# A change to a kernel

A Trainium2 kernel in raw Bass. Each change is traced through the code before it is run; then its result is given, and at the end why.

## The inputs

From the reference program:

~~~python
D_MODEL = 1024
BATCH = 1
SEQ = 256
DEPTH = 2
DEC_BATCH = 8
DEC_SEQ = 1
PAST_LEN = 2048
PAGE_SIZE = 128
N_EVEN = (DEPTH + 1) // 2
N_ODD = DEPTH // 2
GLA_HEADS = 4
GLA_DV = D_MODEL // 2 // GLA_HEADS
GLA_DK = GLA_DV // 2
GLA_KW = GLA_HEADS * GLA_DK
GLA_VW = GLA_HEADS * GLA_DV
GLA_GATE_RANK = 16
GLA_TAU = 16.0
GLA_CHUNK = 16
CONV_CH = D_MODEL // 2
CONV_WIDTH = 31
IN0_SIZES = (GLA_KW, GLA_KW, GLA_VW, GLA_VW, GLA_GATE_RANK, 2 * CONV_CH)
IN0_WIDTH = sum(IN0_SIZES)
MIX0_WIDTH = GLA_VW + CONV_CH
POOL_WINDOWS = (2, 4, 8, 16)
POOL_GROUPS = len(POOL_WINDOWS)
POOL_GC = D_MODEL // POOL_GROUPS
POOL_BUF = max(POOL_WINDOWS) - 1
MOE_GROUPS = 4
MOE_EXPERTS = 4
MOE_TOPK = 2
MOE_FF = 512
ALPHA = (2 * DEPTH) ** 0.25
BETA = (8 * DEPTH) ** -0.25
LN_EPS = 1e-5
kernel_name = "hybrid_gla_conformer_pool_hmoe_step"
~~~

The reference program's inputs, by name, type and shape:

~~~text
x_prompt: float32 [1, 256, 1024]
x_sample: float32 [8, 1, 1024]
state_gla: float32 [1, 8, 4, 64, 128]
state_conv: float32 [1, 8, 30, 512]
state_pool: float32 [1, 8, 15, 1024]
c_prompt: float32 [1, 1024]
c_sample: float32 [8, 1024]
w_ada: float32 [2, 2, 1024, 3072]
b_ada: float32 [2, 2, 3072]
ln_g: float32 [2, 2, 1024]
ln_b: float32 [2, 2, 1024]
w_in_even: float32 [1, 1024, 2576]
w_a2: float32 [1, 16, 256]
b_a: float32 [1, 256]
gla_norm_g: float32 [1, 512]
conv_w: float32 [1, 31, 512]
conv_b: float32 [1, 512]
conv_ln_g: float32 [1, 512]
conv_ln_b: float32 [1, 512]
w_out_even: float32 [1, 1024, 1024]
w_grp_pool: float32 [1, 4, 256, 256]
pool_scale: float32 [1, 1024]
w_out_odd: float32 [1, 1024, 1024]
w_coarse: float32 [2, 1024, 4]
b_coarse: float32 [2, 4]
w_fine: float32 [2, 4, 1024, 4]
b_fine: float32 [2, 4, 4]
w_gate: float32 [2, 4, 4, 1024, 512]
w_up: float32 [2, 4, 4, 1024, 512]
w_down: float32 [2, 4, 4, 512, 1024]
~~~

## The kernel

This version passes the check below. Parts that the changes do not touch are left out, as marked.

~~~python
from contextlib import ExitStack
import numpy as np
import concourse.bass as bass
from concourse import mybir
F32 = mybir.dt.float32
I32 = mybir.dt.int32
BF16 = mybir.dt.bfloat16
ALU = mybir.AluOpType
ACT = mybir.ActivationFunctionType
AX_X = mybir.AxisListType.X
P = 128
D = 1024
KD = D // P
SEQ = 256
NS = 8
T = SEQ + NS
TT = 3
HEADS, DK, DV = 4, 64, 128
TAPS = 31
HIST = TAPS - 1
CC = 4
PBUF = 15
WINDOWS = (2, 4, 8, 16)
EXPERTS = 16
FF = 512
KF = FF // P
C = 32
MAXCH = EXPERTS + (2 * T) // C + 1
STEPS = (T + C - 1) // C
ALPHA = (2 * 2) ** 0.25
EPS = 1e-5
TAU = 16.0
LEVELS = 7
RAMP = 16
NONE = 8192.0
FAR = 1e30
ADA_UNITS, ADA_FRONT = 6, 4
PIECES = [(0, 0, 4), (0, 4, 6), (1, 0, 4), (1, 4, 6), (2, 0, 3), (2, 3, 4), (2, 4, 6), (3, 0, 4), (3, 4, 6)]
V_LNG, V_LNB, V_BA, V_GN, V_CB, V_CLG, V_CLB, V_PS, V_CW = 96, 128, 160, 162, 166, 170, 174, 178, 186
V_ALL = V_CW + TAPS * CC
K_ID, K_ONE, K_TRI = 0, 128, 256
K_MASK = 384
K_SELB = K_MASK + LEVELS * 128
K_TOKENS = K_SELB + NS * DK
K_SLOT = K_TOKENS + SEQ + 4 * NS
K_BASE = K_SLOT + C
K_NCH = K_BASE + MAXCH + 2
K_TOK = K_NCH + STEPS
K_RCNT = K_TOK + TT
K_SELP = K_RCNT + 4 * RAMP
K_SELC = K_SELP + 4 * NS
K_VALID = K_SELC + 2 * NS
K_DESC = K_VALID + TT
K_HEAD = K_DESC + 4
K_NONE = K_HEAD + 7
K_FOLD = K_NONE + EXPERTS
K_ALL = K_FOLD + 20
NSLOT = 10
RING = 6
LATE0 = 3200
HOMES = [[4, 5, 0, 6, 7, 8, 1, 2, 3, 9], [6, 7, 8, 1, 5, 0, 3, 9, 4, 2]]
# ... lines 62 to 75 left out
PLAN = load_plan()
SLOT = dict(PLAN)
FILL = {n: [s for m, s in PLAN[:i + 1] if len(m) == 2].count(SLOT[n]) for i, (n, _) in enumerate(PLAN)}
ORDER = [n for n, _ in PLAN]
def last_held(name):
    return [n for n in ORDER[:ORDER.index(name)] if SLOT[n] == SLOT[name]][-1:]
# ... lines 82 to 120 left out
    def __init__(self, eng, sem):
        self.eng, self.sem, self.value, self.done = eng, sem, {}, []
    def __call__(self, ins, signal=None):
        s = self.sem if signal is None else signal
        ins.then_inc(s, 1)
        self.value[s.name] = self.value.get(s.name, 0) + 1
        self.done.append((s, self.value[s.name]))
        return ins
    def sync(self, back=0):
        if len(self.done) > back:
            self.eng.wait_ge(*self.done[-1 - back])
def build(nc, I, O):
    with ExitStack() as ctx:
        def sb(name, shape, dt=F32):
            return ctx.enter_context(nc.sbuf_tensor(name, shape, dt))
        def sem(name):
            return ctx.enter_context(nc.semaphore(name))
        BIG = 9152 + 128 + 3 * KD * T
# ... lines 139 to 161 left out
        used = [0]
        def part(cols, restart=None):
            if restart is not None:
                used[0] = restart
            a = used[0]
            used[0] += cols
            assert used[0] <= 9152, used[0]
            return work[:, a:a + cols]
# ... lines 170 to 194 left out
        TAPPED = len(tapped)
        SHARED = [(c, j) for c in (1, 3) for j in range(TAPS)] + [(2, j) for j in range(TAPS - 4, TAPS)]
        NSHARED = len(SHARED)
# ... lines 198 to 203 left out
        PW = 16 + SEQ
# ... lines 205 to 210 left out
        silu = part(P, 0)
        hid = part(P)
        hidt = part(P)
        ysb = part(2 * P)
# ... lines 215 to 217 left out
        both = part(2 * TT * C).rearrange("p (i t c) -> p i t c", i=2, t=TT)
        pk = part(TT * C).rearrange("p (t c) -> p t c", t=TT)
        NCH = MAXCH + 1
# ... lines 221 to 243 left out
        tabs = part(2 * NCH)
# ... lines 245 to 255 left out
        banks = ctx.enter_context(nc.psum_tensor("bank", [P, 8, 512], F32))
        bank = [banks[:, i, :] for i in range(8)]
        ASIDE = (12, 13, 14, 22, 23)
        def ada_bank(i):
            if i in ASIDE:
                return bank[7][:, 2 * P:]
            return bank[7 if i < 2 * ADA_UNITS else 3]
        def ada_rows_bank(i):
            return bank[6 if i <= 2 * ADA_UNITS or i == 22 else 2]
        fold = cT[:, 9 * KD:9 * KD + 18].rearrange("p (h w) -> p h w", h=2)
        GFIN, ROUTE = bank[0][:, 0:2 * DV], bank[6][:, 256:512]
        RANKS = bank[0][:, 0:64]
        POOLED = bank[6][:, 0:KD * NS]
        LN_SUM, LN_VAR = [bank[i][:, 0:T] for i in (4, 0, 0, 0)], [bank[i][:, 0:T] for i in (5, 1, 1, 1)]
        GU, TABS = bank[0][:, 0:2 * P], bank[6][:, 2 * P:3 * P]
        GATH, Y = bank[1][:, 0:2 * P], bank[7][:, 0:2 * P]
        SUM = [bank[2 + i // 2][:, SEQ * (i % 2):SEQ * (i % 2 + 1)] for i in range(KD)]
        SAMPLES, SAMPLES_T = bank[6][:, 0:DK], bank[6][:, P:2 * P]
        MEAN_PART, VAR_PART = ([bank[i][:, 0:T] for i in n] for n in ((5, 0, 1, 0), (0, 4, 4, 4)))
        LOGITS, LOGITS_S = [bank[i][:, 0:SEQ] for i in (0, 4)], [bank[i][:, 0:NS] for i in (1, 5)]
        TURNED = 2 * TT + 1
        ACT_TILES = 6
        GROUPS = (3, 0, 1, 2)
        GROUP_TILES = [2 * g + c for g in GROUPS for c in range(2)]
# ... lines 280 to 286 left out
        FINAL_AFFINE = {n: I[n].rearrange("l s d -> (l s) d")[3:4, :] for n in ("ln_g", "ln_b")}
        XT = [banks[:, 0:2, :], banks[:, 2:4, :], banks[0:NS, 6:8, :]]
# ... lines 289 to 299 left out
        def E(name):
            if name not in ev:
                ev[name] = sem(name)
            return ev[name]
        def unit_free(eng, name):
            for n in last_held(name):
                if n[0] == "ada":
                    eng.wait_ge(E("ada_units"), n[1] + 1)
                elif n[0] == "in":
                    eng.wait_ge(E("z_done"), Z_TILES.index((n[1], 3)) + 1)
                else:
                    eng.wait_ge(E(n[0] + "_done"), 4 * (n[1] + 1))
        def unit_ready(pe, name):
            pe.wait_ge(unit_in[SLOT[name]], 16 * FILL[name])
        def held(s):
            return ring[:, s, :] if s < RING else late[:, s - RING, :] if s < NSLOT - 1 else spare
        def at(s):
            return 4096 * (s + 1) if s < RING else 4096 * (RING + 1) + LATE0 + 4096 * (s - RING) if s < NSLOT - 1 else 0
        def gate_first(l, e):
            return at(SLOT[(l, e, 0)]) < at(SLOT[(l, e, 1)])
        def gate_and_up(l, e):
            a, b = sorted(at(SLOT[(l, e, i)]) for i in range(2))
            whole = arena[:, :]
            return bass.AP(whole.tensor, whole.offset + a, [whole.ap[0], (b - a, 2), (1, 4096)])
        def expert_fills(l, e, n):
            per_layer = len(range(e % n, EXPERTS, n))
            return 16 * (l * per_layer + e // n + 1)
        def slot(name, m):
            return held(SLOT[name]).rearrange("p (k n) -> p k n", k=m)
        def bcast(ap, shape):
            return ap.broadcast_to(shape)
        w_in = I["w_in_even"][0]
        zcols = {"q": 0, "k": 256, "v": 512, "g": 1024, "alr": 1536, "ua": 1552, "ug": 2064}
        def ksplit(ap):
            return ap.rearrange("(k p) n -> p k n", p=P)
        def ada_slice(i):
            s, n = divmod(i, ADA_UNITS)
            return ksplit(I["w_ada"][s // 2, s % 2][:, FF * n:FF * (n + 1)])
        def unit_source(name):
            kind, n = name
            if kind == "ada":
                return ada_slice(n)
            if kind == "in":
                a = zcols["q" if n == "qk" else n]
                return ksplit(w_in[:, a:a + FF])
            return ksplit(I["w_out_even" if kind == "out0" else "w_out_odd"][0][:, FF * n:FF * (n + 1)])
        ONCE = {n: sem(n) for n in ("table_ready", "bounds_ready", "hots_ready", "tabs_done", "tabs_copied",
                                 "samples_copied", "samples_turned")}
        M = [{**ONCE, **{n: sem(f"{n}{l}") for n in (
            "pick_half", "picked", "gathered", "chunk_ready", "gu_half", "gu_done", "silu_done", "hid_done", "hid_turned", "down_done", "y_copied", "scat_ready", "scattered")}} for l in range(2)]
        LN_BASE = [0, KD, 2 * KD + 1, 3 * KD + 1]
        VEC_ROWS = []
# ... lines 352 to 358 left out
        N_ROWS, N_SMALL, N_ROUTE = len(VEC_ROWS), 2, 14
        def ln_gain(idx, k):
            return vec[:, V_LNG + KD * idx + k:V_LNG + KD * idx + k + 1]
        def ln_bias(idx, k):
            return vec[:, V_LNB + KD * idx + k:V_LNB + KD * idx + k + 1]
        Z_UNITS = ("qk", "ug", "ua", "v", "g")
        Z_TILES = ([("alr", 0), ("qk", 0), ("la", 0), ("la", 1)] + [("qk", n) for n in range(1, 4)]
                   + [(nm, n) for n in range(4) for nm in ("ug", "ua")] + [(nm, n) for nm in ("v", "g") for n in range(4)])
        Z_BANK = [0, 1, 2, 3, 4, 5, 0] + [4 + i % 2 for i in range(16)]
        Z_BY = ["d" if nm in ("la", "ua") else "a" for nm, _ in Z_TILES]
        Z_COUNT = {w: Z_BY.count(w) for w in "ad"}
        def h_ready(eng, idx, k):
            if k < ACT_TILES:
                eng.wait_ge(E("ln_h"), ACT_TILES * idx + k + 1)
            else:
                eng.wait_ge(E("ln_h_last"), (KD - ACT_TILES) * idx + k - ACT_TILES + 1)
        def z_free(eng, i):
            eng.wait_ge(E("z_copied_" + Z_BY[i]), Z_BY[:i + 1].count(Z_BY[i]))
        def tap(j, c):
            return vec[:, V_CW + j * CC + c:V_CW + j * CC + c + 1]
        ATTENTION = ("v_tr0", "v_tr1", "vs_tr", "hist_done", "o_done", "kl_tr", "conv_rows_tr", "gfin_done", "os_done")
        def attended(name):
            return E("attention_step"), ATTENTION.index(name) + 1
        block = ctx.enter_context(nc.Block())
        @block.sync
        def _(sp):
            sp.dma_start(cs[0:1, 0, :], I["c_prompt"]).then_inc(s_c, 16)
            sp.dma_start(cs[1:9, 0, :], I["c_sample"]).then_inc(s_c, 16)
            sp.dma_start(con[:, 0:K_MASK], I["shape_constants"][:, 0:K_MASK]).then_inc(s_con, 16)
            def fill(name):
                sp.dma_start(slot(name, KD), unit_source(name)).then_inc(unit_in[SLOT[name]], 16)
            def expert_unit(l, i, e):
                name = ("w_gate", "w_up", "w_down")[i if i == 2 or gate_first(l, e) else 1 - i]
                w = I[name][l, e % 4, e // 4]
                return w.rearrange("(k p) n -> p k n" if i == 2 else "(p k) n -> p k n", p=P)
            def fill_expert(l, e, i):
                if i == 0:
                    sp.dma_start(slot((l, e, i), KD), expert_unit(l, i, e)).then_inc(first_in[e % 4], 16)
                elif i == 1:
                    for half in range(2):
                        fill_half(l, e, half)
                else:
                    sp.dma_start(slot((l, e, i), KF), expert_unit(l, i, e)).then_inc(down_in[e % 4], 16)
            def fill_half(l, e, half):
                ks = slice(KD // 2 * half, KD // 2 * (half + 1))
                sp.dma_start(slot((l, e, 1), KD)[:, ks, :], expert_unit(l, 1, e)[:, ks, :])\
                    .then_inc((second_in, second_in2)[half][e % 3], 16)
            def through(l, e):
                return sp.value_load(tab[l][0:1, e + 1:e + 2], min_val=1, max_val=MAXCH)
            def fill_rest(l):
                sp.wait_ge(M[l]["table_ready"], l + 1)
                for e in range(3, EXPERTS):
                    chunks = through(l, e - 3)
                    for half in range(2):
                        sp.wait_ge(M[l][("gu_half", "gu_done")[half]], chunks)
                        fill_half(l, e, half)
                    fill_expert(l, e, 2)
                    sp.wait_ge(M[l]["down_done"], chunks)
                    if e < EXPERTS - 1:
                        fill_expert(l, e + 1, 0)
# ... lines 419 to 505 left out
        def _(pe):
            mm, tr = nc.tensor.matmul, nc.tensor.transpose
            pending = []
            def keep_warm(n, b):
                for _ in range(n):
                    mm(bank[b][:, 0:2 * P], ident, con[:, 0:2 * P], start=True, stop=True)
            def ada_unit(i, columns=True):
                if i == 0:
                    pe.wait_ge(E("cT_ready"), 1)
                if i >= 1:
                    pe.wait_ge(E("ada_rows_copied"), i)
                unit_ready(pe, ("ada", i))
                w = slot(("ada", i), KD)
                for k in range(KD):
                    for hf in range(2):
                        r = 64 * (k % 2) + 32 * hf
                        last = mm(ada_rows_bank(i)[r:r + 32, 0:2 * P], cT[:, 9 * k:9 * k + 32], w[:, k, 2 * P * hf:2 * P * (hf + 1)],
                                  start=(k < 2), stop=(k >= KD - 2), tile_position=(0, r))
                last.then_inc(E("ada_units"), 1)
                if columns:
                    ada_columns()
                pending.append(i)
# ... lines 528 to 540 left out
            def column_sums(name, src, dst):
                n = len(src)
                for i in range(n):
                    last = mm(dst, ones, src[i], start=(i == 0), stop=(i == n - 1))
                last.then_inc(E(name), 1)
            def partial_sums(dst, src, tiles, first):
                for q, m in enumerate(tiles):
                    last = mm(dst[C * q:C * (q + 1), :], ones[:, 0:C], src[:, m, :], start=first is not False, stop=not first,
                              tile_position=(0, C * q))
                return last
            def spread_sum(n, dst, name):
                pe.wait_ge(E("ln_part_copied"), n)
                mm(dst, ones, ln_part[:, :], start=True, stop=True).then_inc(E(name), 1)
            def layer_norm_sum(idx, half):
                pe.wait_ge(E("ln_r"), LN_BASE[idx] + 4 * half + 4)
                last = partial_sums(MEAN_PART[idx], t1, range(4 * half, 4 * half + 4), not half)
                if half:
                    last.then_inc(E("ln_part_done"), 1)
            def layer_norm_sum_x(idx):
                keep_warm(3, 7)
                for half in range(2):
                    pe.wait_ge(E("ln_r"), LN_BASE[idx] + 4 * half + 5)
                    last = partial_sums(MEAN_PART[idx], x, range(4 * half, 4 * half + 4), not half)
                last.then_inc(E("ln_part_done"), 1)
            def layer_norm_mean(idx):
                spread_sum(2 * idx + 1, LN_SUM[idx], "ln_sum")
            def layer_norm_var(idx):
                for half in range(2):
                    pe.wait_ge(E("ln_sq"), 4 * idx + 2 * half + 2)
                    last = partial_sums(VAR_PART[idx], t2, range(4 * half, 4 * half + 4), not half)
                last.then_inc(E("ln_part_done"), 1)
            def layer_norm_spread(idx):
                spread_sum(2 * idx + 2, LN_VAR[idx], "ln_var")
            def token_major(use, src):
                for t in range(TT):
                    n = min(P, T - t * P)
                    for hf in range(2):
                        b = bank[2 * t + hf]
                        for m in range(4):
                            last = tr(b[0:n, P * m:P * (m + 1)], src[:, 4 * hf + m, t * P:t * P + n], ident)
                        last.then_inc(E("tm_tr"), 1)
            def token_major_out():
                def turn_x(t, k):
                    n = min(P, T - t * P)
                    return tr(XT[t][:, k // 4, P * (k % 4):P * (k % 4 + 1)], x[:, k, t * P:t * P + n], ident)
# ... lines 586 to 599 left out
                def part(dst, k, tokens):
                    q = C * (k % 4)
                    return mm(dst[q:q + 20, :], wr[:, l, k, :], h[:, k, tokens], start=(k < 4), stop=(k >= 4),
                              tile_position=(0, q))
# ... lines 604 to 619 left out
            def ranks(l):
                pe.wait_ge(E("route_mask"), l + 1)
                pe.wait_ge(E("tm_a"), TURNED * l + 1)
                flat = mask4.rearrange("p t n -> p (t n)")
                mm(RANKS, tri, flat, start=True, stop=False)
                mm(RANKS[:, 2 * EXPERTS:3 * EXPERTS], ident, con[:, K_NONE:K_NONE + EXPERTS], start=False, stop=False)
                mm(RANKS[:, 3 * EXPERTS:], ones[0:NS, :], flat[0:NS, 2 * EXPERTS:3 * EXPERTS], start=False, stop=False)
                mm(RANKS[:, EXPERTS:3 * EXPERTS], ones, flat[:, 0:2 * EXPERTS], start=False, stop=False)
                for t in range(2, TT + 1):
                    last = mm(RANKS[:, EXPERTS * t:], ones, flat[:, 0:EXPERTS * (TT + 1 - t)], start=False, stop=(t == TT))
                last.then_inc(E("route_ranks"), 1)
            def moe(l):
                m = M[l]
                def gather(n):
                    pe.wait_ge(m["picked"], n)
                    for t in range(TT):
                        for q in range(4):
                            last = mm(GATH[C * q:C * (q + 1), :].rearrange("p (k i) -> p k i", k=KD), pk[:, t, :],
                                      htm[:, t, :].rearrange("p (k q i) -> p q k i", k=KD, q=4)[:, q],
                                      start=(t == 0), stop=(t == TT - 1), tile_position=(0, C * q))
                    last.then_inc(m["gathered"], 1)
                def tables():
                    pe.wait_ge(m["hots_ready"], l + 1)
                    for n in range(2 * TT):
                        i, t = divmod(n, TT)
                        for q in range(4):
                            last = mm(TABS[C * q:C * (q + 1), 0:2 * NCH], hot_r[:, i, t, :],
                                      hot_c[:, i, t].rearrange("p b c -> p (b c)"), start=(n == 0),
                                      stop=(n == 2 * TT - 1), tile_position=(0, C * q))
                    last.then_inc(m["tabs_done"], 1)
                def gate_up(wgu, ks):
                    for k in ks:
                        for q in range(4):
                            cols = wgu[:, :, FF * k:FF * (k + 1)].rearrange("p a (j q i) -> p q a j i", j=KF, q=4)[:, q]
                            last = mm(GU[C * q:C * (q + 1), :].rearrange("p (a j i) -> p a j i", a=2, j=KF),
                                      hgc[:, C * k:C * (k + 1)], cols, start=(k == 0), stop=(k == KD - 1),
                                      tile_position=(0, C * q))
                    return last
                def down(wd):
                    for q in range(4):
                        for dq in range(4):
                            last = mm(Y[C * dq:C * (dq + 1), :], hidt[:, C * q:C * (q + 1)],
                                      wd[:, q, 2 * P * dq:2 * P * (dq + 1)], start=(q == 0), stop=(q == 3),
                                      tile_position=(0, C * dq))
                    last.then_inc(m["down_done"], 1)
                def rows_ready(n):
                    pe.wait_ge(m["scat_ready"], n)
                    pe.wait_ge(m["y_copied"], n)
                def sample_sums(final=False):
                    for q in range(4):
                        last = mm(SAMPLES[C * q:C * (q + 1), :], sct[:, SEQ:], ysb[:, DK * q:DK * (q + 1)], start=False, stop=final,
                                  tile_position=(0, C * q), skip_group_check=True)
                    return last
                def scatter(final=False):
                    for b in range(2):
                        for dq in range(4):
                            r = slice(C * dq, C * (dq + 1))
                            last = mm(SUM[2 * dq + b], ysb[r, P * b:P * (b + 1)], sct[r, 0:SEQ], start=False, stop=final and b == 1,
                                      tile_position=(C * dq, 0), skip_group_check=True)
                    return last
                pe.wait_ge(E("tm_a"), TURNED * l + 2 * TT)
                pe.wait_ge(E("logits_zeroed"), l + 1)
                pe.wait_ge(m["table_ready"], l + 1)
                pe.wait_ge(m["bounds_ready"], l + 1)
                def bounds_of(e0):
                    n = min(3, EXPERTS - e0)
                    word = pe.value_load(bounds[l][0:1, e0 // 3:e0 // 3 + 1], min_val=0, max_val=2 ** 24 - 1)
                    return [pe.snap(((word >> (6 * i)) & 63).with_bounds(min_val=0, max_val=MAXCH)) for i in range(n + 1)]
                first_bounds = bounds_of(0)
                gather(1)
                tables()
                pe.wait_ge(E("tm_a"), TURNED * (l + 1))
                for n in ("y_copied", "scat_ready"):
                    pe.sem_inc(m[n], 1)
                def expert(e, lo, hi):
                    wgu, wd = gate_and_up(l, e), slot((l, e, 2), KF)
                    with pe.Fori(lo, hi) as g:
                        g1, g2 = pe.snap(g + 1), pe.snap(g + 2)
                        pe.wait_ge(m["chunk_ready"], g1)
                        pe.wait_ge(first_in[e % 4], expert_fills(l, e, 4))
                        pe.wait_ge(second_in[e % 3], expert_fills(l, e, 3))
                        gate_up(wgu, range(KD // 2)).then_inc(m["gu_half"], 1)
                        pe.wait_ge(second_in2[e % 3], expert_fills(l, e, 3))
                        gate_up(wgu, range(KD // 2, KD)).then_inc(m["gu_done"], 1)
                        rows_ready(g1)
                        gather(g2)
                        scatter()
                        sample_sums().then_inc(m["scattered"], 1)
                        pe.wait_ge(m["hid_turned"], g1)
                        pe.wait_ge(E("ada_copied"), (5, 9)[l])
                        pe.wait_ge(down_in[e % 4], expert_fills(l, e, 4))
                        down(wd)
# ... lines 712 to 769 left out
            def level(s):
# ... lines 771 to 776 left out
                for hd in range(HEADS):
                    o, r = bank[2 * (s % 2) + hd % 2], slice(DK * (hd % 2), DK * (hd % 2 + 1))
                    for tt in range(n):
                        tq = tt if s <= LEVELS else 1
# ... lines 781 to 810 left out
            def spread_v(i):
                if i >= 2:
                    pe.wait_ge(E("vb_taken"), i - 1)
                for bb in range(2):
                    b = 2 * i + bb
                    for r in range(2):
                        last = mm(bank[2 + i % 2][DK * r:DK * (r + 1), SEQ * bb:SEQ * (bb + 1)].rearrange(
                                      "p (a n) -> p a n", a=2),
                                  con[0:NS, K_SELB + DK * b:K_SELB + DK * (b + 1)], vs4[:, r], start=True, stop=True)
                last.then_inc(E("vb_done"), 1)
            spread_v(0)
            spread_v(1)
            pe.wait_ge(E("level_copied"), LEVELS + 2)
            for hd in range(HEADS):
                o = bank[hd // 2][:, SEQ * (hd % 2):SEQ * (hd % 2 + 1)]
                mm(o.rearrange("p (b t) -> p b t", b=2), vtm[:, 0, P * hd:P * (hd + 1)], att[:, hd, 0:3:2, :],
                   start=True, stop=False)
                last = mm(o[:, P:SEQ], vtm[:, 1, P * hd:P * (hd + 1)], att[:, hd, 1, :], start=False, stop=True)
            last.then_inc(E("attention_step"), 1)
            pe.wait_ge(E("kl_ready"), 1)
# ... lines 831 to 842 left out
            for hd in range(HEADS):
                r = slice(DK * (hd % 2), DK * (hd % 2 + 1))
                for tt in range(2):
                    last = mm(GFIN[r, DV * (hd // 2):DV * (hd // 2 + 1)], kltm[:, 2 * (hd // 2) + tt, r],
                              vtm[:, tt, P * hd:P * (hd + 1)], start=(tt == 0), stop=(tt == 1))
            last.then_inc(E("attention_step"), 1)
            pe.wait_ge(E("o_copied"), 2)
            for i in range(2):
                last = mm(bank[(1, 7)[i]][:, :], ones, t1[:, 2 * i:2 * i + 2, 0:SEQ], start=True, stop=True)
            ada_unit(4)
            pe.wait_ge(E("state_new"), 1)
            for a in range(2):
                for b in range(NS):
                    for hd in (2 * a, 2 * a + 1):
                        r = slice(DK * (hd % 2), DK * (hd % 2 + 1))
                        last = mm(bank[2 + hd % 2][:, NS * a + b:NS * a + b + 1], state[r, b, DV * a:DV * (a + 1)],
                                  q_[r, a, SEQ + b:SEQ + b + 1], start=True, stop=True)
            last.then_inc(E("attention_step"), 1)
            pe.wait_ge(E("os_copied"), 2)
            mm(bank[5][:, 0:HEADS * NS], ones, t1[:, 0:4, SEQ:T], start=True, stop=True).then_inc(E("norm_sums"), 1)
            pe.wait_ge(E("cn_r"), 1)
            pe.wait_ge(E("tap_added"), NSHARED)
            partial_sums(bank[3][:, 0:T], t1[:, CC:], range(CC), None).then_inc(E("norm_sums"), 1)
            pe.wait_ge(E("cn_part_copied"), 1)
            mm(bank[3][:, 0:T], ones, ln_part[:, :], start=True, stop=True).then_inc(E("norm_sums"), 1)
            ada_unit(5, False)
            pe.wait_ge(E("norm_sq"), 1)
            partial_sums(bank[0][:, 0:T], t2, range(HEADS), None).then_inc(E("norm_sums"), 1)
            pe.wait_ge(E("norm_sq"), 3)
            partial_sums(bank[4][:, 0:T], t2[:, CC:], range(CC), None).then_inc(E("norm_sums"), 1)
            ada_columns()
            pe.wait_ge(E("cn_part_copied"), 2)
            mm(bank[4][:, 0:T], ones, ln_part[:, :], start=True, stop=True).then_inc(E("norm_sums"), 1)
            ada_columns()
            ada_unit(6)
# ... lines 878 to 881 left out
            last.then_inc(E("on_spread"), 1)
            def projection(name, idx, src, b0, src_ready, order, units):
                for m in range(KD):
                    if m >= 4:
# ... lines 886 to 895 left out
                    if m == 5:
                        layer_norm_sum(idx, 0)
                    if m in units:
                        ada_unit(units[m])
                layer_norm_sum(idx, 1)
            projection("out0", 0, acc, 0, lambda i: (E("cn_silu"), i + 1) if i < CC else (E("out0_src"), i - CC + 1),
                       (4, 5, 6, 7, 0, 1, 2, 3), {1: 7, 3: 8})
            layer_norm_mean(0)
# ... lines 904 to 913 left out
            pe.wait_ge(E("logits_taken"), 1)
            ada_unit(12, False)
            ranks(0)
            pe.wait_ge(E("tm_a"), 3)
            ada_unit(13)
            ada_unit(14)
# ... lines 920 to 955 left out
            pe.wait_ge(E("grp_copied"), 5)
            projection("out1", 2, t2, 4, lambda i: (E("grp_copied"), i + 1), GROUP_TILES, {3: 18, 5: 19})
            layer_norm_mean(2)
            ada_unit(20)
# ... lines 960 to 970 left out
            ranks(1)
            pe.wait_ge(E("tm_a"), TURNED + 3)
            ada_unit(23)
            ada_columns()
# ... lines 975 to 977 left out
        def _(act):
            fn = nc.scalar.activation
            A = Steps(act, act_n)
            def copy(dst, src, signal=None, scale=1.0):
                return A(fn(dst, src, ACT.Copy, scale=scale), signal)
            def ada_unit(i):
                act.wait_ge(E("ada_units"), i + 1)
                if i >= 2:
                    act.wait_ge(E("ada_tr"), i - 1)
                copy(ada_rows[:, i % 2, :], ada_rows_bank(i)[:, 0:2 * P], E("ada_rows_copied"))
# ... lines 988 to 1000 left out
            def z_tile(i):
# ... lines 1002 to 1006 left out
                elif name == "qk" and n < 2:
                    copy(q_[:, n, :], b[:, 0:T], E("z_copied_a"), scale=DK ** -0.5)
                elif name == "qk":
                    copy(k_[:, n - 2, :], b[:, 0:T], E("z_copied_a"))
# ... lines 1011 to 1018 left out
            def level_exp(s):
                act.wait_ge(E("level_diff"), s)
                A(fn(dE[:, 2 * SEQ * (s % 2):2 * SEQ * (s % 2 + 1)], dE[:, 2 * SEQ * (s % 2):2 * SEQ * (s % 2 + 1)],
                     ACT.Exp), E("level_exp"))
# ... lines 1023 to 1069 left out
                copy(t1[:, 2 * i:2 * i + 2, 0:SEQ], bank[i][:, :].rearrange("p (a t) -> p a t", a=2), E("o_copied"))
            act.wait_ge(*attended("kl_tr"))
            copy(kltm, bank[7][:, :].rearrange("p (a n) -> p a n", a=4), E("kl_copied"))
            taps(55, NSHARED)
            act.wait_ge(*attended("conv_rows_tr"))
            copy(conv_rows[0:HIST + NS, :], bank[5][0:HIST + NS, :], E("conv_rows_copied"))
            act.wait_ge(*attended("gfin_done"))
            copy(gfin, GFIN.rearrange("p (a n) -> p a n", a=2), E("gfin_copied"))
            ada_unit(4)
            act.wait_ge(*attended("os_done"))
            for r in range(2):
                copy(t1[:, r:4:2, SEQ:T], bank[2 + r][:, 0:2 * NS].rearrange("p (a t) -> p a t", a=2), E("os_copied"))
            warmed = iter(range(8))
            def warm_up(func):
                i = next(warmed)
                A(fn(warm[:, i:i + 1], epsb[:, :], func))
            warm_up(ACT.Sqrt)
            act.wait_ge(E("norm_sums"), 2)
            copy(ln_part[:, :], bank[3][:, 0:T], E("cn_part_copied"))
            act.wait_ge(E("norm_c"), 1)
            A(fn(t2[:, 0:4, :], t1[:, 0:4, :], ACT.Square), E("norm_sq"))
            for p in range(2):
                act.wait_ge(E("norm_c"), p + 2)
                c = slice(4 + 2 * p, 6 + 2 * p)
                A(fn(t2[:, c, :], t1[:, c, :], ACT.Square), E("norm_sq"))
            act.wait_ge(E("norm_sums"), 4)
            A(fn(rstd4, bank[0][:, 0:T], ACT.Sqrt, scale=1.0 / DV, bias=epsb[:, 0:1]), E("norm_std"))
            act.wait_ge(E("norm_sums"), 5)
            copy(ln_part[:, :], bank[4][:, 0:T], E("cn_part_copied"))
            ada_unit(5)
            act.wait_ge(E("norm_sums"), 6)
            A(fn(stat[:, :], bank[4][:, 0:T], ACT.Sqrt, scale=1.0 / (C * FF), bias=epsb[:, 0:1]), E("norm_std"))
            warm_up(ACT.Silu)
            for c in range(CC):
                act.wait_ge(E("cn_hat"), c // 2 + 1)
                A(fn(acc[:, 4 + c, :], t1[:, 4 + c, :], ACT.Silu, scale=vec[:, V_CLG + c:V_CLG + c + 1],
                     bias=vec[:, V_CLB + c:V_CLB + c + 1]), E("cn_silu"))
            for i in range(6, 9):
                ada_unit(i)
            def layer_norm(idx, units=()):
                s = idx + 1
                act.wait_ge(E("ln_part_done"), 2 * idx + 1)
                copy(ln_part[:, :], MEAN_PART[idx], E("ln_part_copied"))
                for p in range(4):
                    act.wait_ge(E("ln_c"), 4 * idx + p + 1)
                    A(fn(t2[:, 2 * p:2 * p + 2, :], t1[:, 2 * p:2 * p + 2, :], ACT.Square), E("ln_sq"))
                for i in units[:1]:
                    ada_unit(i)
                act.wait_ge(E("ln_part_done"), 2 * idx + 2)
                copy(ln_part[:, :], VAR_PART[idx], E("ln_part_copied"))
                act.wait_ge(E("ln_var"), idx + 1)
                A(fn(stat[:, :], LN_VAR[idx], ACT.Sqrt, scale=1.0 / (C * D), bias=epsb[:, 0:1]), E("ln_std"))
                for i in units[1:]:
                    ada_unit(i)
                act.wait_ge(E("modulation"), idx + 1)
                for m in range(ACT_TILES):
                    act.wait_ge(E("ln_n"), 4 * idx + m // 2 + 1)
                    A(fn(h[:, m, 0:SEQ], t1[:, m, 0:SEQ], ACT.Identity, scale=ada[:, s, KD + m, 0:1],
                         bias=ada[:, s, m, 0:1]), E("ln_h"))
                if idx == 1:
                    act.wait_ge(E("ln_n"), 4 * idx + 4)
                    ada_unit(16)
                    for i, m in enumerate(GROUP_TILES):
                        A(fn(x[:, m, :], t1[:, m, :], ACT.Identity, scale=ln_scaled[:, 0, KD + m:KD + m + 1],
                             bias=ln_scaled[:, 1, KD + m:KD + m + 1]), E("x_copied"))
                        if i == 3:
                            ada_unit(17)
            def token_major(use, dst, t):
                n = min(P, T - t * P)
                for hf in range(2):
                    act.wait_ge(E("tm_tr"), 2 * TT * use + 2 * t + hf + 1)
                    copy(dst[0:n, t, :].rearrange("p (k m i) -> p m k i", k=KD, m=KD)[:, 4 * hf:4 * (hf + 1)],
                         bank[2 * t + hf][0:n, :].rearrange("p (m i k) -> p m k i", m=4, k=KD), E("tm_a"))
            def routing_logits(l):
                act.wait_ge(E("logits_zeroed"), l + 1)
                act.wait_ge(E("route_logits"), 3 * l + 2)
                A(fn(lgt[:, 0:SEQ], LOGITS[l], ACT.Identity, bias=br[:, l:l + 1]), E("route_lg"))
            def routing_exp(l, i):
                act.wait_ge(E("route_d"), 2 * l + i)
                A(fn(small[5 * i - 4], small[5 * i - 5], ACT.Exp), E("route_e"))
            def moe(l):
                m = M[l]
                act.wait_ge(m["table_ready"], l + 1)
                total = act.value_load(tab[l][0:1, EXPERTS:EXPERTS + 1], min_val=EXPERTS, max_val=MAXCH)
                with act.Fori(0, total) as g:
                    g1 = act.snap(g + 1)
                    act.wait_ge(m["gu_done"], g1)
                    fn(silu, GU[:, 0:P], ACT.Silu).then_inc(m["silu_done"], 1)
                    act.wait_ge(m["down_done"], g1)
                    act.wait_ge(m["scattered"], g1)
                    fn(ysb, Y, ACT.Copy).then_inc(m["y_copied"], 1)
            def route(l, units):
                routing_logits(l)
                token_major(l, htm, 0)
                routing_exp(l, 1)
                token_major(l, htm, 1)
                routing_exp(l, 2)
                if l:
                    act.wait_ge(E("mix0_stored"), 2)
                token_major(l, htm, 2)
                nothing = lambda n: ysb.unsqueeze(1).broadcast_to([P, n, 2 * P])
                act.wait_ge(E("tm_a"), TURNED * l + 2 * TT)
                A(fn(banks[:, 3:6, :].rearrange("p b (a n) -> p (b a) n", a=2), nothing(6), ACT.Copy))
                for i in units:
                    ada_unit(i)
                A.sync()
                A(fn(bank[2].rearrange("p (a n) -> p a n", a=2), nothing(2), ACT.Copy))
                act.wait_ge(M[l]["tabs_copied"], l + 1)
                A(fn(SAMPLES, ysb[:, 0:DK], ACT.Copy), E("tm_a"))
            warm_up(ACT.Sqrt)
            layer_norm(0, (9, 10))
            ada_unit(11)
            route(0, (12, 13, 14))
            moe(0)
            warm_up(ACT.Sqrt)
            layer_norm(1, (15,))
            act.wait_ge(E("pool_rows_tr"), 1)
            for i in range(2):
# ... lines 1188 to 1205 left out
        def _(dve):
            v = nc.vector
            S = Steps(dve, dve_n)
            def tt(out, a, b, op, signal=None):
                return S(v.tensor_tensor(out, a, b, op), signal)
            def ts(out, a, s1, s2, op0, op1, signal=None):
                return S(v.tensor_scalar(out, a, s1, s2, op0, op1), signal)
            def stt(out, a, s, b, op0, op1, signal=None):
                return S(v.scalar_tensor_tensor(out=out, in0=a, scalar=s, in1=b, op0=op0, op1=op1), signal)
            def one_op(out, a, s1, op, signal=None):
                return S(v.tensor_scalar(out, a, s1, None, op), signal)
# ... lines 1217 to 1249 left out
            def fold_norm(s):
                g, b = (ln_scaled[:, i, KD * (s - 1):KD * s].unsqueeze(2).broadcast_to([P, KD, 9]) for i in range(2))
                shift, scale, spare = (ada[:, s, KD * i:KD * (i + 1), :] for i in range(3))
                S.sync()
                tt(spare, scale, b, ALU.mult)
                tt(scale, scale, g, ALU.mult)
                S.sync()
                tt(shift, shift, spare, ALU.add, E("modulation"))
            def modulate0():
                S.sync()
                tt(h[:, :, SEQ:T], x[:, :, SEQ:T], ada[:, 0, KD:2 * KD, 1:9], ALU.mult)
                S.sync()
                tt(h[:, :, SEQ:T], h[:, :, SEQ:T], ada[:, 0, 0:KD, 1:9], ALU.add)
                for k in range(KD):
                    ts(h[:, k, 0:SEQ], x[:, k, 0:SEQ], ada[:, 0, KD + k, 0:1], ada[:, 0, k, 0:1], ALU.mult, ALU.add,
                       E("h0_ready"))
            def projected(name, s, b0):
                S.sync()
                for m in range(KD):
                    dve.wait_ge(E(name + "_done"), m + 1)
                    src = bank[b0 + m % 4][:, 0:T]
                    tt(stat[:, NS * m:NS * (m + 1)], src[:, SEQ:T], ada[:, s, 2 * KD + m, 1:9], ALU.mult)
                    stt(t1[:, m, 0:SEQ], src[:, 0:SEQ], ada[:, s, 2 * KD + m, 0:1], x[:, m, 0:SEQ], ALU.mult, ALU.add,
                        E(name + "_taken"))
                    S.sync(1)
                    tt(t1[:, m, SEQ:T], stat[:, NS * m:NS * (m + 1)], x[:, m, SEQ:T], ALU.add, E("ln_r"))
            def clear_chunk(l):
                S(v.memset(lgt[:, T:], 0.0))
                S(v.memset(mask4[:, TT, :], 0.0))
                S(v.memset(ysb, 0.0))
                S(v.memset(tabf, 0.0))
                S(v.memset(sct, 0.0), E("logits_zeroed"))
            def layer_norm(idx):
                dve.wait_ge(E("ln_sum"), idx + 1)
                for p in range(4):
                    stt(t1[:, 2 * p:2 * p + 2, :], LN_SUM[idx].unsqueeze(1).broadcast_to([P, 2, T]), -1.0 / (C * D),
                        (t1, x)[idx % 2][:, 2 * p:2 * p + 2, :], ALU.mult, ALU.add, E("ln_c"))
                def modulation():
                    ada_copy(idx + 1, 3 if idx == 1 else 0)
                    fold_norm(idx + 1)
                if idx < 2:
                    modulation()
                dve.wait_ge(E("ln_std"), idx + 1)
                S(v.reciprocal(stat[:, :], stat[:, :]))
                S.sync()
                for p in range(4):
                    if idx == 2 and p == 2:
                        modulation()
                    tt(t1[:, 2 * p:2 * p + 2, :], t1[:, 2 * p:2 * p + 2, :],
                       stat[:, :].unsqueeze(1).broadcast_to([P, 2, T]), ALU.mult, E("ln_n"))
                s = idx + 1
                S.sync()
                tt(h[:, :, SEQ:T], t1[:, :, SEQ:T], ada[:, s, KD:2 * KD, 1:9], ALU.mult)
                S.sync()
                tt(h[:, :, SEQ:T], h[:, :, SEQ:T], ada[:, s, 0:KD, 1:9], ALU.add, E("h_samples"))
                for k in range(ACT_TILES, KD):
                    ts(h[:, k, 0:SEQ], t1[:, k, 0:SEQ], ada[:, s, KD + k, 0:1], ada[:, s, k, 0:1], ALU.mult, ALU.add,
                       E("ln_h_last"))
                if idx != 1:
                    scale_x(idx, 0)
            def scale_x(idx, k0):
                for k in range(k0, k0 + 2):
                    ts(x[:, k, :], t1[:, k, :], ln_scaled[:, 0, KD * idx + k:KD * idx + k + 1],
                       ln_scaled[:, 1, KD * idx + k:KD * idx + k + 1], ALU.mult, ALU.add)
# ... lines 1314 to 1333 left out
            def gated(n):
                i = Z_TILES.index(("ua", n))
                dve.wait_ge(E("z_done"), i + 1)
                dve.wait_ge(E("z_copied_a"), Z_BY[:i].count("a"))
                tt(glu[:, n, HIST:HIST + T], bank[Z_BANK[i]][:, 0:T], sg[:, n, :], ALU.mult, E("z_copied_d"))
            def level_diff(s):
                b2 = 2 ** (s - 1)
                S.sync()
                view = lambda ap: ap.rearrange("p (m s j) -> p m s j", s=2, j=b2)
                bb, dd = view(bcum), view(dE[:, 2 * SEQ * (s % 2):2 * SEQ * (s % 2 + 1)])
                m = SEQ // b2
                ref = bb[:, :, 0, b2 - 1:b2].broadcast_to([P, m, b2])
                tt(dd[:, :, 1, :], bb[:, :, 1, :], ref, ALU.subtract)
                tt(dd[:, :, 0, :], ref, bb[:, :, 0, :], ALU.subtract, E("level_diff"))
            def level_qk(s):
                dve.wait_ge(E("level_exp"), s)
                if s >= 3:
                    dve.wait_ge(E("level_done"), s - 1)
                ex = dE[:, 2 * SEQ * (s % 2):2 * SEQ * (s % 2 + 1)].rearrange("p (a t) -> p a t", a=2)
                c = slice(SEQ * (s % 2), SEQ * (s % 2 + 1))
                tt(qt[:, :, c], q_[:, :, 0:SEQ], ex, ALU.mult)
                tt(kt[:, :, c], k_[:, :, 0:SEQ], ex, ALU.mult, E("level_qk"))
# ... lines 1356 to 1377 left out
            def taps(i0, i1):
                for c, j in tap_order[i0:i1]:
                    if j == 0:
                        ts(t1[:, 4 + c, 0:SEQ], glu[:, c, 0:SEQ], tap(0, c), vec[:, V_CB + c:V_CB + c + 1],
                           ALU.mult, ALU.add)
                    else:
                        dve.wait_ge(*newest[c])
                        stt(t1[:, 4 + c, 0:SEQ], glu[:, c, j:j + SEQ], tap(j, c), t1[:, 4 + c, 0:SEQ], ALU.mult, ALU.add,
                            None)
                    newest[c] = S.done[-1]
# ... lines 1388 to 1408 left out
            def state_update(i):
                dve.wait_ge(E("vb_done"), i + 1)
                b = bank[2 + i % 2]
                for a in range(2):
                    pv = b.rearrange("p (b a n) -> p b a n", b=2, a=2)[:, :, a, :]
                    tt(pv, pv, k_[:, a, SEQ + 2 * i:SEQ + 2 * i + 2].unsqueeze(2).broadcast_to([P, 2, DV]), ALU.mult)
                S.sync()
                tt(state[:, 2 * i:2 * i + 2, :], state[:, 2 * i:2 * i + 2, :],
                   b.rearrange("p (b n) -> p b n", b=2), ALU.add, E("state_new") if i == 3 else E("vb_taken"))
# ... lines 1418 to 1511 left out
            def routing(l):
# ... lines 1513 to 1560 left out
                ranks, count = RANKS[:, 0:TT * EXPERTS].rearrange("p (t n) -> p t n", t=TT), RANKS[:, TT * EXPERTS:]
                wide4 = lambda ap, n: ap.unsqueeze(1).unsqueeze(1).broadcast_to([P, 2, TT, n])
                tt(over, count.unsqueeze(2).broadcast_to([P, EXPERTS, STEPS]),
                   con[:, K_NCH:K_NCH + STEPS].unsqueeze(1).broadcast_to([P, EXPERTS, STEPS]), ALU.is_gt)
# ... lines 1565 to 1576 left out
                S.sync()
                tt(past, pslot.unsqueeze(3).broadcast_to([P, 2, TT, NCH + 1]),
                   wide4(con[:, K_BASE:K_BASE + NCH + 1], NCH + 1), ALU.is_ge)
                S.sync()
                S(v.tensor_reduce(psum_c, past, AX_X, ALU.add))
                tt(hot_b, past[:, :, :, 0:NCH], past[:, :, :, 1:NCH + 1], ALU.subtract)
                S.sync(1)
                stt(pslot, psum_c, -float(C), pslot, ALU.mult, ALU.add)
# ... lines 1585 to 1602 left out
                tt(hot_c[:, :, :, 0, :], hot_b,
                   con[:, K_TOK:K_TOK + TT].unsqueeze(1).unsqueeze(3).broadcast_to([P, 2, TT, NCH]), ALU.mult)
                tt(hot_c[:, :, :, 1, :], hot_b, wsel.rearrange("p (i t) -> p i t", i=2).unsqueeze(3).broadcast_to(
                    [P, 2, TT, NCH]), ALU.mult, M[l]["hots_ready"])
                scale_x(2 * l, 6)
                ada_copy(*((2, 0), (3, 4))[l])
            def moe(l):
                m = M[l]
                s = 2 * l + 1
                gate = ada[:, s, 2 * KD:, :]
                dve.wait_ge(m["gathered"], 1)
                S(v.transpose(hgc, GATH), m["chunk_ready"])
                dve.wait_ge(m["tabs_done"], l + 1)
                S(v.tensor_copy(tabs, TABS[:, 0:2 * NCH]), m["tabs_copied"])
                dve.wait_ge(m["tabs_copied"], l + 1)
                dve.wait_ge(m["table_ready"], l + 1)
                total = dve.value_load(tab[l][0:1, EXPERTS:EXPERTS + 1], min_val=EXPERTS, max_val=MAXCH)
                with dve.Fori(0, total) as g:
                    g1, g2 = dve.snap(g + 1), dve.snap(g + 2)
                    dve.wait_ge(m["silu_done"], g1)
                    v.scalar_tensor_tensor(out=hid, in0=silu, scalar=tabs[:, bass.ds(NCH + g, 1)], in1=GU[:, P:2 * P],
                                           op0=ALU.mult, op1=ALU.mult).then_inc(m["hid_done"], 1)
                    dve.wait_ge(m["hid_done"], g1)
                    v.transpose(hidt, hid).then_inc(m["hid_turned"], 1)
                    dve.wait_ge(m["gathered"], g2)
                    v.transpose(hgc, GATH).then_inc(m["chunk_ready"], 1)
                    dve.wait_ge(m["scattered"], g1)
                    v.tensor_scalar(sct, tokens, tabs[:, bass.ds(g, 1)], None, ALU.is_equal)\
                        .then_inc(m["scat_ready"], 1)
                dve.wait_ge(m["scattered"], dve.snap(total + 1))
                raw = stat[:, 0:NS * KD].rearrange("p (k b) -> p k b", k=KD)
                S(v.tensor_copy(smp.rearrange("p (i n) -> p i n", i=2), SAMPLES.unsqueeze(1).broadcast_to([P, 2, DK])),
                  m["samples_copied"])
                for i in range(KD):
                    if i == 4:
                        dve.wait_ge(m["samples_turned"], l + 1)
                        for hf in range(2):
                            r = slice(DK * hf, DK * (hf + 1))
                            view = lambda ap: ap.rearrange("p (q r) b -> p r q b", r=2)
                            tt(view(raw[r]), SAMPLES_T[r].rearrange("p (r h q b) -> p h r q b", r=2, h=2, q=4)[:, hf],
                               view(gate[r, :, 1:9]), ALU.mult)
# ... lines 1644 to 1680 left out
        def _(pool):
            v = nc.gpsimd
            B = Steps(pool, pool_n)
            def store(dst, src):
                stores[0] += 1
                pool.dma_start(dst, src).then_inc(s_out, 16)
# ... lines 1687 to 1737 left out
                def picks(g, g1):
                    v.tensor_tensor(flat, all_r, all_b[:, :, bass.ds(g, 1)].broadcast_to([P, 2 * TT, C]), ALU.mult)\
                        .then_inc(m["pick_half"], 1)
                    pool.wait_ge(m["pick_half"], g1)
                    v.tensor_tensor(pk, both[:, 0], both[:, 1], ALU.add).then_inc(m["picked"], 1)
# ... lines 1743 to 1776 left out
_INS = ["x_prompt", "x_sample", "state_gla", "state_conv", "state_pool", "c_prompt", "c_sample", "w_ada", "b_ada",
# ... lines 1778 to 1780 left out
_OUTS = [(1, SEQ, D), (NS, 1, D), (1, 1, HEADS, DK, DV), (1, 1, HIST, FF), (1, 1, PBUF, D),
         (1, NS, HEADS, DK, DV), (1, NS, HIST, FF), (1, NS, PBUF, D)]
def kernel(**inputs):
# ... lines 1784 to 1790 left out
    for name, a in arrays.items():
        ins[name[3:]] = nc.dram_tensor(name, a.shape, mybir.dt.from_np(a.dtype), kind="ExternalInput").ap()
    outs = [nc.dram_tensor(f"out_{i}", s, F32, kind="ExternalOutput").ap() for i, s in enumerate(_OUTS)]
# ... lines 1794 to 1797 left out
~~~

## The check

Each version is built for the chip and then run in the instruction-level simulator with its race detector on. The run must end, and the outputs must be finite and agree with the reference within bounds. A version can fail by a data race, a semaphore race, a deadlock, NaN or inf, wrong values, a read of memory that it has not written, or a refusal by the build. The simulator fills memory that was never written with NaN and refuses most reads of bytes that still belong to an earlier tile.

## Change 1, to the kernel above

~~~diff
--- before.py
+++ after.py
@@ -390,7 +390,7 @@
             def expert_unit(l, i, e):
                 name = ("w_gate", "w_up", "w_down")[i if i == 2 or gate_first(l, e) else 1 - i]
                 w = I[name][l, e % 4, e // 4]
-                return w.rearrange("(k p) n -> p k n" if i == 2 else "(p k) n -> p k n", p=P)
+                return w.rearrange("(p k) n -> p k n", p=P)
             def fill_expert(l, e, i):
                 if i == 0:
                     sp.dma_start(slot((l, e, i), KD), expert_unit(l, i, e)).then_inc(first_in[e % 4], 16)
@@ -650,8 +650,8 @@
                 def gate_up(wgu, ks):
                     for k in ks:
                         for q in range(4):
-                            cols = wgu[:, :, FF * k:FF * (k + 1)].rearrange("p a (j q i) -> p q a j i", j=KF, q=4)[:, q]
-                            last = mm(GU[C * q:C * (q + 1), :].rearrange("p (a j i) -> p a j i", a=2, j=KF),
+                            cols = wgu[:, :, FF * k + P * q:FF * k + P * (q + 1)]
+                            last = mm(GU[C * q:C * (q + 1), :].rearrange("p (a n) -> p a n", a=2),
                                       hgc[:, C * k:C * (k + 1)], cols, start=(k == 0), stop=(k == KD - 1),
                                       tile_position=(0, C * q))
                     return last
@@ -689,6 +689,7 @@
                 gather(1)
                 tables()
                 pe.wait_ge(E("tm_a"), TURNED * (l + 1))
+                pe.wait_ge(m["tabs_copied"], l + 1)
                 for n in ("y_copied", "scat_ready"):
                     pe.sem_inc(m[n], 1)
                 def expert(e, lo, hi):
@@ -850,6 +851,7 @@
             for i in range(2):
                 last = mm(bank[(1, 7)[i]][:, :], ones, t1[:, 2 * i:2 * i + 2, 0:SEQ], start=True, stop=True)
             ada_unit(4)
+            ada_unit(5, False)
             pe.wait_ge(E("state_new"), 1)
             for a in range(2):
                 for b in range(NS):
@@ -865,7 +867,6 @@
             partial_sums(bank[3][:, 0:T], t1[:, CC:], range(CC), None).then_inc(E("norm_sums"), 1)
             pe.wait_ge(E("cn_part_copied"), 1)
             mm(bank[3][:, 0:T], ones, ln_part[:, :], start=True, stop=True).then_inc(E("norm_sums"), 1)
-            ada_unit(5, False)
             pe.wait_ge(E("norm_sq"), 1)
             partial_sums(bank[0][:, 0:T], t2, range(HEADS), None).then_inc(E("norm_sums"), 1)
             pe.wait_ge(E("norm_sq"), 3)
@@ -1076,6 +1077,7 @@
             act.wait_ge(*attended("gfin_done"))
             copy(gfin, GFIN.rearrange("p (a n) -> p a n", a=2), E("gfin_copied"))
             ada_unit(4)
+            ada_unit(5)
             act.wait_ge(*attended("os_done"))
             for r in range(2):
                 copy(t1[:, r:4:2, SEQ:T], bank[2 + r][:, 0:2 * NS].rearrange("p (a t) -> p a t", a=2), E("os_copied"))
@@ -1096,7 +1098,6 @@
             A(fn(rstd4, bank[0][:, 0:T], ACT.Sqrt, scale=1.0 / DV, bias=epsb[:, 0:1]), E("norm_std"))
             act.wait_ge(E("norm_sums"), 5)
             copy(ln_part[:, :], bank[4][:, 0:T], E("cn_part_copied"))
-            ada_unit(5)
             act.wait_ge(E("norm_sums"), 6)
             A(fn(stat[:, :], bank[4][:, 0:T], ACT.Sqrt, scale=1.0 / (C * FF), bias=epsb[:, 0:1]), E("norm_std"))
             warm_up(ACT.Silu)
@@ -1168,14 +1169,15 @@
                     act.wait_ge(E("mix0_stored"), 2)
                 token_major(l, htm, 2)
                 nothing = lambda n: ysb.unsqueeze(1).broadcast_to([P, n, 2 * P])
+                ada_unit(units[0])
+                A.sync()
+                A(fn(SAMPLES, ysb[:, 0:DK], ACT.Copy))
                 act.wait_ge(E("tm_a"), TURNED * l + 2 * TT)
                 A(fn(banks[:, 3:6, :].rearrange("p b (a n) -> p (b a) n", a=2), nothing(6), ACT.Copy))
-                for i in units:
+                for i in units[1:]:
                     ada_unit(i)
                 A.sync()
-                A(fn(bank[2].rearrange("p (a n) -> p a n", a=2), nothing(2), ACT.Copy))
-                act.wait_ge(M[l]["tabs_copied"], l + 1)
-                A(fn(SAMPLES, ysb[:, 0:DK], ACT.Copy), E("tm_a"))
+                A(fn(bank[2].rearrange("p (a n) -> p a n", a=2), nothing(2), ACT.Copy), E("tm_a"))
             warm_up(ACT.Sqrt)
             layer_norm(0, (9, 10))
             ada_unit(11)
@@ -1617,10 +1619,12 @@
                 dve.wait_ge(m["tabs_copied"], l + 1)
                 dve.wait_ge(m["table_ready"], l + 1)
                 total = dve.value_load(tab[l][0:1, EXPERTS:EXPERTS + 1], min_val=EXPERTS, max_val=MAXCH)
+                columns = lambda ap: ap.rearrange("p (i j) -> p i j", j=KF)
                 with dve.Fori(0, total) as g:
                     g1, g2 = dve.snap(g + 1), dve.snap(g + 2)
                     dve.wait_ge(m["silu_done"], g1)
-                    v.scalar_tensor_tensor(out=hid, in0=silu, scalar=tabs[:, bass.ds(NCH + g, 1)], in1=GU[:, P:2 * P],
+                    v.scalar_tensor_tensor(out=hid.rearrange("p (j i) -> p i j", j=KF), in0=columns(silu),
+                                           scalar=tabs[:, bass.ds(NCH + g, 1)], in1=columns(GU[:, P:2 * P]),
                                            op0=ALU.mult, op1=ALU.mult).then_inc(m["hid_done"], 1)
                     dve.wait_ge(m["hid_done"], g1)
                     v.transpose(hidt, hid).then_inc(m["hid_turned"], 1)
~~~

### Trace

1. Hunks in order.
- `expert_unit`: w_down is loaded as `(p k) n`.
- `gate_up`: group q reads 128 consecutive columns at `FF * k + P * q`; GU is bank 0.
- PE `moe`: adds `wait_ge(m["tabs_copied"], l + 1)`.
- PE: `ada_unit(5, False)` moves to just after `ada_unit(4)`; it uses bank 6 and `ada_units`.
- ACT: `ada_unit(5)` moves to just after `ada_unit(4)`, before the os copies.
- ACT `route`: `units[0]` and the zeroing of SAMPLES (bank 6, columns 0:64) come first. The `tabs_copied` wait goes, and the `tm_a` signal passes to the bank 2 zeroing.
- DVE `moe`: hid is written through `p (j i) -> p i j`, and silu and GU are read through `p (i j) -> p i j`.

2. Does the hidden-unit order still meet w_down? Old: GU partition 32q+c, column 32j+i held unit 128j+32q+i. New: GU partition 32q+c, column n holds unit 128q+n. The DVE step writes hid column 32j+i from column 4i+j, which is unit 128q+4i+j. The Trainium skill (VectorE: DVE Perf Modes) gives the DVE transpose as independent 32x32 blocks, so hidt[32q+i, 32j+c] holds unit 128q+4i+j = 4(32q+i)+j. With p = 32q+i that is 4p+j. `down` multiplies `hidt[:, C*q:...]` by `wd[:, q, ...]`, where its q is the j here, and the new load puts row 4p+k at wd[p, k]. Samples: q=0, i=0, j=0 gives unit 0; q=1, i=5, j=2 gives 128+20+2 = 150 = 4*37+2; q=3, i=31, j=3 gives 511 = 4*127+3. All agree.

3. Shapes. `cols` is [128, 2, 128] and the output is [32, 2, 128], 256 fp32 in one bank. For k=7, q=3 the column end is 3584+512 = 4096, the row end of the view. The a=0 part is gate: the second dim of `gate_and_up` follows the sorted addresses and `gate_first` picks the names; both are untouched. The w_down load has 512 rows over 128 partitions, k=4, matching `slot(..., KF)`. On the DVE all three tensor views are [128, 32, 4], only in1 is in PSUM, and dtypes are fp32. silu, GU and tabs have the same writers and waits as before, and hid is fully covered (4 times 32 columns). The strides cost time, not correctness.

4. `ada_unit(5)`: can PE and ACT block each other? PE `ada_unit(4)` issues its matmuls (`ada_units` 5) and runs `ada_columns()`. PE unit 5 then waits `ada_rows_copied` >= 5, which is ACT's unit 4 copy. That copy follows `gfin_done` and earlier attention steps, all issued by PE before, and ACT's `taps`. So bank 6 is free before PE rewrites it. ACT unit 5 waits `ada_units` >= 6 and `ada_tr` >= 4.

5. Is `ada_tr` 4 reached before PE needs `os_copied`? If unit 3 alone is pending when `ada_unit(4)` runs its columns, they turn unit 3 and the count becomes 4. The `ada_columns` body and the first calls are left out, so this rests on the visible one-behind pattern: unit 5 is called without columns, then two `ada_columns()` drain 4 and 5. Nothing printed contradicts it. `ada_rows[:, 1, :]` is then reused only after unit 3's turn.

6. Is unit 5's weight slot loaded in time? Between the old and new PE places stand only os, norm and conv sums, with no consumer of a unit. `unit_free` waits on `ada_units`, `z_done` and `_done` counts, so no prior occupant finishes in that gap. The sync queue's full order is left out. DVE's `state_new` is needed after unit 5, not before, and the printed state updates use `vb_done` from earlier matmuls.

7. Later waits on that path: PE `ada_unit(6)` still waits `ada_rows_copied` >= 6, now met earlier. The two `ada_columns()` keep their places. ACT's norm copies lose no wait. Bank 6 has no printed user between the two places.

8. Route, layer 0. ACT `ada_unit(12)` waits `ada_units` >= 13, and `ada_rows_bank(12)` is bank 6, columns 0:256, the bank SAMPLES lies in. The zeroing comes after that copy and an `A.sync()`, so unit 12's rows are not destroyed. PE issued unit 12 before `ranks(0)`, and its own unit 13 already needed that copy, so moving it ahead of the banks 3 to 5 fill makes no cycle. The zero source ysb was cleared before `logits_zeroed`, on which ACT waited.

9. Can the SAMPLES write collide with `tables()` in bank 6? `moe` waits only for six `tm_a`, which do not cover it. PE `ada_unit(14)`, however, waits `ada_rows_copied` >= 14, the copy of unit 13, which ACT issues after the SAMPLES write. The Trainium skill (PSUM — Partial Sum Buffer) states that the ScalarE queue is strict FIFO and that updates attached to an engine instruction fire on its completion. Tables come after unit 14, so the order holds. Units 13 and 14 use bank 2. ROUTE shares bank 6, but PE waits `logits_taken` before unit 12; the remaining DVE reads are in left-out routing lines.

10. Layer 1: `ada_rows_bank(22)` is bank 6 and 23 is bank 2. The units tuple is left out; the pattern suggests (22, 23). PE's wait in `ada_unit(23)` covers only unit 22's copy, before the zeroing. The following `ada_columns()` must turn unit 23 if the queue is one behind, and that needs ACT's unit 23 copy, after the zeroing. Its body is unseen, but the printed call closes the gap on this reading.

11. Does the early zero survive tables? `start=(n == 0)` for each q clears the bits of all of bank 6 in each quadrant. The first `sample_sums`, without start, therefore overwrites columns 0:64 and sets the bits, and later ones add. Each q covers all 64 columns, so the sum starts from its first term whatever the zeros. This is right with or without zero data.

12. Does DVE's TABS read stay ahead of the first sample matmul? Formerly through ACT's wait and `tm_a`. Now PE waits `tabs_copied` >= l+1 before raising `y_copied` and `scat_ready`, and every scatter follows. DVE raises it after `gathered` 1 and `tabs_done`, both issued earlier by PE, so no cycle forms. `tm_a` per layer remains 6+1 = TURNED, and its last increment now follows bank 2 in FIFO order after banks 3 to 5.

13. Weighing: the layout algebra closes exactly, and the removed wait is replaced. The riskiest access is the early SAMPLES write in bank 6, closed by PE's `ada_rows_copied` waits in `ada_unit(14)` and in the columns after `ada_unit(23)`. The residual risks are a bank 6 race in layer 1 and the unseen `ada_tr` lag. The forecast is a pass.

Verdict before the run: it passes the check (chance of passing: 82 in 100).

### Result

The version passed the check. It also gave the right result on a Trainium2 chip.

## Why change 1 passed

A near version failed with a data race:

~~~text
PsumBankConflict: PSUM bank conflict (core 0): PE WRITE(bank) and the earlier DVE READ(bank) both use PSUM bank 6, partitions 0-31, and nothing orders them: the earlier instruction is DVE instruction #288 and engine PE is only synchronized with DVE instructions through #287.
Prior Instruction I-6621 : DVE TensorCopy wait:S[tabs_done]>=1 out=[dt.float32@arena_set+30885:[[44288, 128], [1, 68]]] in=[dt.float32@bank_set+3328:[[4096, 128], [1, 68]]]  update:S[tabs_copied]++1
[cut]
~~~

From that version to this one:

~~~diff
--- before.py
+++ after.py
@@ -690,4 +690,5 @@
                 tables()
                 pe.wait_ge(E("tm_a"), TURNED * (l + 1))
+                pe.wait_ge(m["tabs_copied"], l + 1)
                 for n in ("y_copied", "scat_ready"):
                     pe.sem_inc(m[n], 1)
~~~

The easiest break was the order between DVE's read of `TABS` and the first sample matmuls, since both use bank 6. In the kernel before the change, ACT waited for `tabs_copied`, zeroed `SAMPLES`, then raised the last `tm_a` that PE waits for. The change zeroes `SAMPLES` early and drops that ACT wait, so `tm_a` no longer says anything about the copy of `tabs`.

The added `pe.wait_ge(m["tabs_copied"], l + 1)` restores the order before PE raises `y_copied` and `scat_ready`, and so before any scatter.

The near version lacks only that line. Its message names the DVE TensorCopy that waits on `tabs_done`, updates `tabs_copied` and reads 68 columns at offset 3328: bank 6 begins at 3072, and column 256 with 2 * 34 columns is `TABS[:, 0:2 * NCH]`. PE was synchronized only through DVE #287, likely the first `v.transpose(hgc, GATH)`, seen through `chunk_ready`. The PE write to partitions 0-31 is likely the q = 0 matmul of `sample_sums`; the message does not print its operands.

The deciding rule is in the message and in the PSUM page: two engines may not use one bank and quadrant unordered, even at disjoint columns. The hidden-unit reordering also holds: both sides name unit 4p + k.

The trace in hindsight. The forecast was right. Step 12 decided it: it names the old path through ACT and `tm_a`, and the new PE wait that replaces it. Step 13 ranks the early `SAMPLES` write as riskiest, while the near run shows the `TABS` read as the exposed access; step 13 does record that "the removed wait is replaced". Steps 4, 5, 6, 9 and 10 rest partly on left-out lines, among them ACT's `taps`, `ada_columns`, the sync queue's order, the routing reads of bank 6 and layer 1's units tuple. The pass settles in the simulator the `ada_tr` lag, the slot loading and layer 1's bank 6 order; the chip result was also right, though it proves no ordering.

To carry over. When a zeroing write that carried a completion signal is moved earlier, list every wait its engine made before that signal, and check that the consumer is still ordered behind each one, directly or through another signal, by PSUM bank and quadrant rather than by columns.
